# Hybrid attention and gated recurrence layer with top-2 routed experts

A Trainium2 kernel in Tile, and a series of changes to it. Each change is traced through the code, then its result is given.

The kernel projects normalised tokens on TensorE, mixes them with attention pairs and recurrent heads, adds the output projection to the residual, and routes each token to two of 32 experts. Router ranks place up to C = 104 tokens of each expert into `idx` and `tab`; every expert then gathers its rows from `mrows`, runs gate, up and down matmuls on high and low weight halves, and, for all but the final expert, adds its result to `out2` by indirect DMA. The list `steps` interleaves the first phase of one expert with the down projection of the one before, and a runtime loop handles experts that hold more than C tokens. Tiles come from tagged pools, and the framework derives semaphores from tile accesses and from the kernel's own `add_manual_dep` calls, while a pool slot is reused once all accessors of its old tile are done. A last pass normalises the rows of `out2`, with the rows of the final expert finished separately.

## The inputs

The reference program's inputs, by name, type and shape:

~~~text
x: float32 [1, 1024, 1024]
meta_tokens: float32 [16, 1024]
lb_logits: float32 [2, 512]
g_mix: float32 [1, 1024]
w_in: float32 [1, 1024, 3584]
sb_gain: float32 [1, 512]
hg_gain: float32 [1, 512]
w_out: float32 [1, 1024, 1024]
g_ffn: float32 [1, 1024]
w_router_group: float32 [1, 1024, 4]
b_router_group: float32 [1, 4]
w_router_expert: float32 [1, 1024, 32]
b_router_expert: float32 [1, 32]
w_expert_gate: float32 [1, 32, 1024, 512]
w_expert_up: float32 [1, 32, 1024, 512]
w_expert_down: float32 [1, 32, 512, 1024]
g_final: float32 [1024]
~~~

## The kernel

This version passes the check below. Parts that the changes do not touch are left out, as marked.

~~~python
from contextlib import ExitStack
import concourse.bass as bass
import concourse.tile as tile
from concourse import mybir
from concourse._compat import with_exitstack
F32 = mybir.dt.float32
F32R = mybir.dt.float32r
BF16 = mybir.dt.bfloat16
I32 = mybir.dt.int32
U32 = mybir.dt.uint32
AF = mybir.ActivationFunctionType
ALU = mybir.AluOpType
AX = mybir.AxisListType
PSUM = bass.MemoryType.PSUM
DRAM = bass.MemoryType.DRAM
P = 128
T = 1024
M = 16
W = M + T
NT = T // P
D = 1024
KD = D // P
EPS = 1e-6
def bcast(ap, n):
    return bass.AP(tensor=ap.tensor, offset=ap.offset, ap=[[0, P], [1, n]])
@with_exitstack
def kernel_body(
    ctx: ExitStack,
    tc: tile.TileContext,
    x: bass.AP,
    meta_tokens: bass.AP,
    lb_logits: bass.AP,
    g_mix: bass.AP,
    w_in: bass.AP,
    sb_gain: bass.AP,
    hg_gain: bass.AP,
    w_out: bass.AP,
    g_ffn: bass.AP,
    w_router_group: bass.AP,
    b_router_group: bass.AP,
    w_router_expert: bass.AP,
    b_router_expert: bass.AP,
    w_expert_gate: bass.AP,
    w_expert_up: bass.AP,
    w_expert_down: bass.AP,
    g_final: bass.AP,
    out: bass.AP,
):
    nc = tc.nc
# ... lines 50 to 52 left out
    def pool(name, bufs, side="left", **kw):
        return tc.tile_pool(name=name, bufs=bufs, side=side, reuse_waits="tile", **kw)
    const = ctx.enter_context(pool("const", 1))
    dram = ctx.enter_context(tc.tile_pool(name="dram", bufs=1, space=DRAM))
    psum = ctx.enter_context(tc.tile_pool(name="psum", bufs=2, space=PSUM))
    def after(first, then):
        tc.add_manual_dep(then.ins, first.ins.name, mybir.DependencyInfo(mybir.DependencyClass.Sync, mybir.DependencyReason.DATA), reason="pace")
    def bank(tag):
        return psum.tile([P, 512], F32, name=tag, tag=tag)
    def bank4(tag):
        return bank(tag).rearrange("p (a b) -> p a b", b=P)
    ones = const.tile([P, P], F32, name="ones")
    nc.vector.memset(ones, 1.0)
    ident = const.tile([P, P], F32, name="ident")
    nc.gpsimd.affine_select(ident, ones, pattern=[[1, P]], compare_op=ALU.is_equal, fill=0.0,
                            base=0, channel_multiplier=-1)
    small = const.tile([P, 18], F32, name="small")
    nc.vector.memset(small[:, 0:1], 0.0)
    nc.vector.memset(small[:, 1:17], -0.5)
    zero, mhalf = small[:, 0:1], small[:, 1:17]
    nc.scalar.activation(small[:, 17:18], zero, AF.Sigmoid)
    def mixed_rows(i, n):
        return mixed[i // 4].rearrange("(u p) d -> p u d", p=P)[:, i % 4:i % 4 + n, :]
    def rstd_of(pl, ss, n, count, tag, eng=nc.vector, **kw):
        np_ = ss.shape[0]
        v = pl.tile([P, 2, n], F32, name=tag, tag=tag, **kw)
        eng.tensor_scalar(v[:np_, 0, :], ss, 1.0 / count, EPS, op0=ALU.mult, op1=ALU.add)
        nc.gpsimd.tensor_tensor(v[:np_, 1, :], v[:np_, 0, :], mhalf[:np_, :n], op=ALU.pow)
        return v[:, 1, :]
    NE, NG, EG, C = 32, 4, 8, 104
    rt = ctx.enter_context(pool("rt", 1))
    iota = rt.tile([P, P], F32, name="iota")
    nc.gpsimd.iota(iota, pattern=[[1, P]], base=0, channel_multiplier=0, allow_small_or_imprecise_dtypes=True)
    tokb = rt.tile([P, NT], F32, name="tokb")
    nc.gpsimd.iota(tokb, pattern=[[P, NT]], base=-T, channel_multiplier=1, allow_small_or_imprecise_dtypes=True)
    eid = rt.tile([P, NT, 2], F32, name="eid")
    rank = rt.tile([P, NT, 2], F32, name="rank")
    gate = rt.tile([P, NT, 2], F32, name="gate")
    tab = rt.tile([P, 2, NE], F32, name="tab")
    idx = rt.tile([P, NE], I32, name="idx")
    cnt = rt.tile([P, NE], F32, name="cnt")
    mixed = [dram.tile([4 * P, D], F32, name=f"mixed{i}") for i in range(2)]
    mrows = dram.tile([T, D], F32, name="mrows")
    a_ctx, m_ctx, h_ctx, w_ctx = ExitStack(), ExitStack(), ExitStack(), ExitStack()
    apool = a_ctx.enter_context(pool("apool", 1, side="right"))
    aH = apool.tile([P, KD, W], F32R, name="aH")
    aL = apool.tile([P, KD, W], F32R, name="aL")
    mc = m_ctx.enter_context(pool("mc", 1))
    FULL = [(0, 346), (346, 348), (694, 346)]
    START = [(0, 272), (272, 384), (656, 384)]
    REAL = [(M, 512), (M + 512, 512)]
# ... lines 104 to 107 left out
    gm = att.tile([P, NT + 1, 4, 64], F32, name="gm", tag="av", bufs=1).rearrange("p a b c -> p (a b c)")[:, :D]
    def load_rows(i):
        n = M if i < 0 else P
        xt = att.tile([P, W], F32, name="xt", tag=("beta1", "keep")[i % 2], bufs=2)[:n, :D]
        nc.sync.dma_start(xt, meta_tokens if i < 0 else x2[P * i:P * i + P])
        return xt
    def norm_rows(i, xt):
        n = M if i < 0 else P
        c0 = 0 if i < 0 else M + P * i
        ss = att.tile([P, 1], F32, name="xss")[:n]
        xn = att.tile([P, W], F32, name="xn", tag=("kh", "kl")[i % 2])[:n, :D]
        nc.scalar.activation(xn, xt, AF.Square, accum_out=ss)
        r = rstd_of(att, ss, 1, D, "rx")[:n]
        nc.vector.scalar_tensor_tensor(xn, xt, r, gm[:n], op0=ALU.mult, op1=ALU.mult)
        for h in range(2):
            pt = bank4("tr")
# ... lines 124 to 129 left out
    def merge(*streams, until=None):
        live = list(streams)
        while live:
            st = min(live, key=lambda q: q[0])
            try:
                ns = next(st[1])
                st[0] = max(q[0] for q in live) + 1e-3 if ns is None else st[0] + ns / st[2]
            except StopIteration:
                live.remove(st)
                if st is until:
                    return
# ... lines 141 to 144 left out
    def load_block():
        col = next(blocks, None)
        if col is not None:
            at = (att, dict(tag="qs")) if raws else (wp, dict(bufs=1))
            raws.append((col, at[0].tile([P, KD, P], F32, name="wraw", **at[1])))
            nc.sync.dma_start(raws[-1][1], w_in_k[:, :, col:col + P])
    def split_block(eng=nc.vector):
        if raws:
            col, raw = raws.pop(0)
            hi = wp.tile([P, KD, P], F32R, name="whi")
            nc.scalar.activation(hi, raw, AF.Copy)
            lo = wp.tile([P, KD, P], F32R, name="wlo")
            eng.tensor_tensor(lo, raw, hi.bitcast(F32), op=ALU.subtract)
            halves.append((col, hi, lo))
    def project_chunk(hi, lo, c0, n, evac, at=None):
        ps = bank("pj")
        for k in range(KD):
            nc.tensor.matmul(ps[:, :n], lhsT=hi[:, k], rhs=aH[:, k, c0:c0 + n], start=k == 0, stop=False)
            nc.tensor.matmul(ps[:, :n], lhsT=hi[:, k], rhs=aL[:, k, c0:c0 + n], start=False, stop=False)
            nc.tensor.matmul(ps[:, :n], lhsT=lo[:, k], rhs=aH[:, k, c0:c0 + n], start=False, stop=k == KD - 1)
            if k == KD // 2 - 1:
                if at is not None:
                    at()
                yield 12 * 0.42 * n
        evac(c0, n, ps[:, :n])
        yield 12 * 0.42 * n
    def project(col, chunks, evac):
        got, hi, lo = halves.pop(0)
        assert got == col
        load_block()
        for ci, (c0, n) in enumerate(chunks):
            yield from project_chunk(hi, lo, c0, n, evac, split_block if ci == 1 else None)
# ... lines 177 to 191 left out
    wmeta = mc.tile([P, 2 * P], F32R, name="wmeta")
    nc.gpsimd.memset(wmeta.bitcast(F32), 0.0)
    sbg = mc.tile([P, 512], F32, name="sbg")
    hgg = mc.tile([P, 512], F32, name="hgg")
    def pair_tiles():
        QS = [att.tile([P, T], F32R, name=f"qs{h}", tag="qs") for h in range(2)]
        KH = [att.tile([P, W], F32R, name=f"kh{h}", tag="kh") for h in range(2)]
        KL = [att.tile([P, W], F32R, name=f"kl{h}", tag="kl") for h in range(2)]
        V = att.tile([P, NT + 1, 4, 64], F32R, name="av", bufs=1)
        return QS, KH, KL, V
    def pair_project(pr, QS, KH, KL, V, between):
        vs = stg.tile([P, NT + 1, P], F32, name="stg").rearrange("p a b -> p (a b)")
        def ev_v(c0, n, ps):
            nc.scalar.activation(vs[:, c0:c0 + n], ps, AF.Copy)
        def ev_k(c0, n, ps):
            for h in range(2):
                a, b = slice(64 * h, 64 * h + 64), slice(64 - 64 * h, 128 - 64 * h)
                c = slice(c0, c0 + n)
                nc.scalar.activation(KH[h][a, c], ps[a], AF.Copy)
                nc.vector.tensor_sub(KL[h][a, c], ps[a], KH[h][a, c].bitcast(F32))
                nc.scalar.activation(KH[h][b, c], ps[a], AF.Copy)
                nc.vector.tensor_copy(KL[h][b, c], KL[h][a, c].bitcast(F32))
        def ev_q(c0, n, ps):
            c = slice(c0 - M, c0 - M + n)
            for h in range(2):
                a, b = slice(64 * h, 64 * h + 64), slice(64 - 64 * h, 128 - 64 * h)
                nc.scalar.activation(QS[h][a, c], ps[a], AF.Copy)
                nc.vector.tensor_sub(QS[h][b, c], ps[a], QS[h][a, c].bitcast(F32))
# ... lines 220 to 242 left out
    def pair_attend(pr, QS, KH, KL, V, stored=None):
        beta = {}
        def weights(i, h):
            S = M + P * (i + 1)
            nch = -(-S // 512)
            cut = [(c * S // nch) // 2 * 2 for c in range(nch)] + [S]
            bt = beta[i, h] = att.tile([P, W - P * (1 - i % 2)], F32, name=f"beta{i % 2}", bufs=2)
            keep = att.tile([P, W + 1], F32, name="keep", bufs=2)
# ... lines 251 to 268 left out
        def turn_meta(p, h):
            pt = bank4("tr")
            for u in range(2):
                nc.tensor.transpose(pt[:M, u, :], beta[2 * p + u, h][:, 0:M], ident)
            t = wmeta.rearrange("p (u t) -> p u t", u=2)
            hi, lo = t[64 * h:64 * h + M], t[64 * h + 32:64 * h + 32 + M]
            nc.scalar.activation(hi, pt[:M, 0:2], AF.Copy)
            nc.vector.tensor_sub(lo, pt[:M, 0:2], hi.bitcast(F32))
        def turn(p, h, g):
            pt = bank4("tr")
            n = 3 if g == p else 4
            for q, (s, u) in enumerate(((0, 0), (0, 1), (1, 1)) if g == p else ((0, 0), (0, 1), (1, 0), (1, 1))):
                c = M + P * (2 * g + s)
                nc.tensor.transpose(pt[:, q, :], beta[2 * p + u, h][:, c:c + P], ident)
            hi = att.tile([P, 4, P], F32R, name="wH", bufs=2)
            lo = att.tile([P, 4, P], F32R, name="wL", bufs=2)
            nc.scalar.activation(hi[:, :n], pt[:, :n], AF.Copy)
            nc.vector.tensor_sub(lo[:, :n], pt[:, :n], hi[:, :n].bitcast(F32))
            return hi, lo
        def finish(o4, i0, G):
            o8 = o4[:, :G, :].rearrange("p b (h d) -> p (b h) d", d=64)
            y = att.tile([P, 2 * G, 64], F32, name="oy", bufs=1)
            nc.scalar.activation(y, o8, AF.Square)
            ss = att.tile([P, 8], F32, name="oss")
# ... lines 293 to 301 left out
        def mix(p, h, o, g, hi, lo):
            for t in (hi, lo):
                for s in range(2):
                    c, w = (slice(0, 2 * P), slice(2 * s, 2 * s + 2)) if s == 0 or g < p else (slice(P, 2 * P), slice(2, 3))
                    nc.tensor.matmul(o[:, c], lhsT=V[:, 2 * g + s + 1, 2 * h:2 * h + 2], rhs=t[:, w],
                                     start=g == 0 and s == 0 and t is hi, stop=False)
        pending, turning = iter(()), []
        units = [(p, h) for p in range(NT // 2) for h in range(2)]
        def turn_out(p, oT):
            nonlocal pending
            o4 = bank4("o")
            for u in range(2):
                nc.tensor.transpose(o4[:, u, :], oT[:, P * u:P * u + P], ident)
            pending = finish(o4, 2 * p, 2)
            next(pending)
# ... lines 317 to 319 left out
        for n, (p, h) in enumerate(units):
# ... lines 321 to 343 left out
            if h == 0:
                oT = att.tile([P, 2 * P], F32, name="oT", bufs=1)
# ... lines 346 to 360 left out
    lbt = mc.tile([8, P], F32, name="lbt")
# ... lines 362 to 364 left out
    lbs = mc.tile([P, 4, 4], F32, name="lbs")
# ... lines 366 to 371 left out
    scT = hgp.tile([P, NT, P], F32, name="scT")
    def make_masks(last):
        for B in (1, 2, 4, 8, 16):
            n = 64 // B
            m = mc.tile([P, n, B], F32, name=f"mask{B}")
# ... lines 377 to 381 left out
            if B in (4, 16):
                low = mc.tile([P, n, B], F32, name=f"low{B}")
# ... lines 384 to 387 left out
    def head_tiles():
        Q2 = hgp.tile([P, NT, 192], F32, name="Q2", tag="Q2")
        F = hgp.tile([P, W], F32, name="F", tag="F")
        kR = hgp.tile([P, W], F32, name="kR")
        V = hgp.tile([P, NT + 1, P], F32, name="hv")
        return Q2, F, kR, V
    def head_project(hd, Q2, F, kR, V):
        st = stg.tile([P, NT + 1, P], F32, name="stg").rearrange("p a b -> p (a b)")
        def ev_f(c0, n, ps):
            c = slice(c0, c0 + n)
            nc.scalar.activation(F[:, c], ps, AF.Sigmoid)
            nc.scalar.activation(kR[:, c], ps, AF.Sigmoid, scale=-1.0)
            nc.gpsimd.tensor_scalar(F[:, c], F[:, c], lbc[:, hd:hd + 1], lb[:, hd:hd + 1], op0=ALU.mult, op1=ALU.add)
            nc.gpsimd.tensor_scalar(kR[:, c], kR[:, c], lbc[:, hd:hd + 1], 1.0, op0=ALU.mult, op1=ALU.mult)
        def ev_i(c0, n, ps):
            nc.scalar.activation(st[:, c0:c0 + n], ps, AF.Copy)
        def ev_q(c0, n, ps):
            s = hgp.tile([P, 520], F32, name="hsg", tag="hsg", bufs=2)[:, :512]
            nc.scalar.activation(s, ps, AF.Sigmoid)
            c = (c0 - M) // P
            nc.vector.tensor_tensor(Q2[:, c:c + 4, 0:P], ps.rearrange("p (c t) -> p c t", t=P),
                                    s.rearrange("p (c t) -> p c t", t=P), op=ALU.mult)
# ... lines 410 to 448 left out
    def head_gate(hd, G):
        def ev_g(c0, n, ps):
            s = hgp.tile([P, 520], F32, name="hsg", tag="hsg", bufs=2)[:, :512]
            nc.scalar.activation(s, ps, AF.Sigmoid)
            nc.vector.tensor_tensor(s, ps, s, op=ALU.mult)
            c = (c0 - M) // P
            pt = bank4("tr")
            for u in range(4):
                nc.tensor.transpose(pt[:, u, :], s[:, P * u:P * u + P], ident)
            nc.vector.tensor_tensor(G[:, c:c + 4, :], pt, hgg[:, None, P * hd:P * hd + P].to_broadcast([P, 4, P]), op=ALU.mult)
        yield from project(3072 + P * hd, REAL, ev_g)
    def head_scores(qC, Q2, F, kR):
# ... lines 461 to 463 left out
        for B in (1, 2, 4, 8, 16, 32, 64):
# ... lines 465 to 476 left out
            elif B in (2, 8):
                z3 = hgp.tile([P, 3, T // 2], F32, name="Z3", tag="Q2")
# ... lines 479 to 513 left out
            Tn = hgp.tile([P, na], F32, name=f"T{2 * B}", **(dict(tag="hsg", bufs=2) if B == 1 else {}))
# ... lines 515 to 522 left out
    def head_out(hd, qC, Tb, kR, V, g_tile):
        KT = stg.tile([P, NT + 1, P], F32, name="stg")
# ... lines 525 to 527 left out
        Y = hgp.tile([P, NT, P], F32, name="hY", tag="Q2")
        for g in range(2):
            U = bank4("tr")
# ... lines 531 to 536 left out
            for u in range(4):
                c = 4 * g + u
                S2 = hgp.tile([P, P], F32, name="S", bufs=2)
# ... lines 540 to 543 left out
                S = S2
# ... lines 545 to 549 left out
            ss = hgp.tile([P, 4], F32, name="hss", bufs=2)
# ... lines 551 to 561 left out
    for u in range(4):
# ... lines 563 to 570 left out
        qC = hgp.tile([P, T], F32, name="qC")
        rest, g_tile = [], []
        def gate_block():
            g_tile.append(hgp.tile([P, NT, P], F32, name="hG", tag="F"))
            yield from head_gate(u, g_tile[0])
        def head_mix():
            Tb = yield from head_scores(qC, Q2, F, kR)
            rest.append(head_out(u, qC, Tb, kR, V, g_tile))
            if u < 3:
                yield from rest[0]
# ... lines 581 to 591 left out
    NA, NB_ = 10, 8
    ringB = ctx.enter_context(pool("ringB", NB_, side="right"))
    wop = o_ctx.enter_context(pool("wop", 2, side="right"))
    FIRST, THEN = (0, 1, 4, 5), (2, 3, 6, 7)
    wo = {q: [ringB.tile([P, 2, D], F32R, name=f"wo{q}{u}", tag="w") for u in range(2)] for q in (0, 2, 1)}
    def split_out(ks, tag):
        raw = {}
        for n, k in enumerate(ks + (None,)):
            if k is not None:
                raw[k] = wop.tile([P, D], F32, name="wraw", **tag)
# ... lines 602 to 609 left out
    def router_weights():
        nc.sync.dma_start(gff, bcast(g_ffn, D))
        nc.gpsimd.memset(wr, 0.0)
        nc.sync.dma_start(wr[:, :, :NG], w_router_group[0].rearrange("(k p) n -> p k n", p=P))
        nc.sync.dma_start(wr[:, :, 8:], w_router_expert[0].rearrange("(k p) n -> p k n", p=P))
        nc.sync.dma_start(rbias[:, :NG], bcast(b_router_group, NG))
        nc.sync.dma_start(rbias[:, 8:], bcast(b_router_expert, NE))
        nc.sync.dma_start(grow, g_ffn.rearrange("o (k p) -> (o k) p", p=P))
        gp = bank("tr")
        nc.tensor.transpose(gp[:, :KD], grow, ident[:KD, :KD])
        nc.scalar.activation(gcol[:, :, 0], gp[:, :KD], AF.Copy)
        nc.gpsimd.tensor_tensor(wr, wr, gcol.to_broadcast([P, KD, 8 + NE]), op=ALU.mult)
    def load_mixed(i, k0):
        mx_t = wop.tile([P, 2, 2 * P], F32, name="mxt")
        nc.sync.dma_start(mx_t, mixed_rows(i, 1)[:, 0].rearrange("p (a c) -> p a c", a=2)[:, :, P * k0:P * k0 + 2 * P])
        return mx_t
    def load_sum(i, src):
        ht = wop.tile([P, D], F32, name="ht")
        nc.sync.dma_start(ht, src[P * i:P * i + P])
        return ht
    def turn_mixed(mx_t):
        mH = wop.tile([P, 4, P], F32R, name="mH")
        mL = wop.tile([P, 4, P], F32R, name="mL")
        pt = bank4("tr")
        for k in range(4):
            nc.tensor.transpose(pt[:, k, :], mx_t[:, k // 2, k % 2 * P:k % 2 * P + P], ident)
        nc.scalar.activation(mH, pt, AF.Copy)
        nc.vector.tensor_sub(mL, pt, mH.bitcast(F32))
        return mH, mL
    def half(h, ks, mH, mL, ht):
        hps = bank("pj")
        c = slice(512 * h, 512 * h + 512)
        for k, j in enumerate(ks):
            hi, lo = (w[:, j % 2, c] for w in wo[j // 2])
            nc.tensor.matmul(hps, lhsT=mH[:, k], rhs=hi, start=k == 0, stop=False)
            nc.tensor.matmul(hps, lhsT=mH[:, k], rhs=lo, start=False, stop=False)
            nc.tensor.matmul(hps, lhsT=mL[:, k], rhs=hi, start=False, stop=k == 3)
        nc.vector.tensor_add(ht[:, c], hps, ht[:, c])
        return 2600
    rings = [None, ringB]
    def piece(shape, n):
        return rings[0 if 2 <= n % (NA + NB_) < 2 + NA else 1].tile(shape, F32, name="w", tag="w")
    FLY = [1]
    flying = []
    def paced(t, src):
        flying.append(nc.sync.dma_start(t, src))
        if len(flying) > FLY[0]:
            after(flying[-1 - FLY[0]], flying[-1])
    def load_piece(sel, part, n):
        if part < 4:
            j, w = part // 2, (w_expert_gate, w_expert_up)[part % 2]
            t = piece([P, 4, 512], n)
            paced(t, w[0, sel].rearrange("o (p k) n -> p (o k) n", p=P)[:, 4 * j:4 * j + 4, :])
        else:
            j = part - 4
            t = piece([P, 2, D], n)
            paced(t, w_expert_down[0, sel].rearrange("o (p k) n -> p (o k) n", p=P)[:, 2 * j:2 * j + 2, :])
        return t
    pieces = []
    def load_until(n):
        while len(pieces) < min(n, 6 * NE):
            e, part = divmod(len(pieces), 6)
            pieces.append(load_piece(slice(e, e + 1), part, len(pieces)))
    def route(i, rp, r):
        V = nc.vector
        lg = wk.tile([P, 8 + NE], F32, name="lg", bufs=1)
        V.scalar_tensor_tensor(lg, rp[:, :8 + NE], r, rbias, op0=ALU.mult, op1=ALU.add)
        gl8, le = lg[:, :8], lg[:, 8:].rearrange("p (g e) -> p g e", g=NG)
        gm8 = wk.tile([P, 8], F32, name="gm8")
        V.max(gm8, gl8)
        gi = wk.tile([P, 8], U32, name="gi")
        V.max_index(gi, gm8, gl8)
        out_of = wk.tile([P, NG], F32, name="outof", bufs=1)
        V.tensor_tensor(out_of, iota[:, :NG], gi[:, 0:1].to_broadcast([P, NG]), op=ALU.not_equal)
        V.scalar_tensor_tensor(le, out_of[:, :, None].to_broadcast([P, NG, EG]), -3.0e38, le, op0=ALU.mult, op1=ALU.add)
        e8 = wk.tile([P, 8], F32, name="e8")
        V.max(e8, lg[:, 8:])
        ei = wk.tile([P, 8], U32, name="ei")
        V.max_index(ei, e8, lg[:, 8:])
        A = wk.tile([P, 2, NE], F32, name="A", bufs=1)
        V.tensor_tensor(A, iota[:, None, :NE].to_broadcast([P, 2, NE]), ei[:, 0:2, None].to_broadcast([P, 2, NE]), op=ALU.is_equal)
        As = wk.tile([P, NE], F32R, name="As", bufs=1)
        V.tensor_add(As, A[:, 0, :], A[:, 1, :])
        return A, As, (gl8, gm8, e8, ei)
    def gates(i, A, gl8, gm8, e8, ei):
        V = nc.vector
        d = wk.tile([P, NG], F32, name="gd", bufs=1)
        V.tensor_scalar(d, gl8[:, :NG], gm8[:, 0:1], None, op0=ALU.subtract)
        dv = wk.tile([P, 2], F32, name="dv")
        V.tensor_sub(dv[:, 0:1], e8[:, 0:1], e8[:, 1:2])
        V.tensor_sub(dv[:, 1:2], e8[:, 1:2], e8[:, 0:1])
        sp = wk.tile([P, NG], F32, name="gsp", bufs=1)
        sn = wk.tile([P, NG], F32, name="gsn", bufs=1)
        nc.scalar.activation(sp, d, AF.Sigmoid)
        nc.scalar.activation(sn, d, AF.Sigmoid, scale=-1.0)
        nc.scalar.activation(dv, dv, AF.Sigmoid)
        V.tensor_copy(eid[:, i, :], ei[:, 0:2])
        V.reciprocal(sn, sn)
        pg = wk.tile([P, 2], F32, name="pg")
        V.tensor_tensor(sp, sp, sn, op=ALU.mult)
        V.tensor_reduce(pg[:, 0:1], sp, axis=AX.X, op=ALU.add)
        V.reciprocal(pg[:, 1:2], pg[:, 0:1])
        V.tensor_scalar(gate[:, i, :], dv, pg[:, 1:2], None, op0=ALU.mult)
        gv = wk.tile([P, 2, NE], F32, name="gv", bufs=1)
        V.tensor_tensor(gv, A, gate[:, i, :, None].to_broadcast([P, 2, NE]), op=ALU.mult)
        return gv
    def place(i, A, As, at):
        V = nc.vector
        rp = bank("tr")
        nc.tensor.matmul(rp[:, :NE], lhsT=ones, rhs=asum, start=True, stop=False)
        nc.tensor.matmul(rp[:, :NE], lhsT=tri, rhs=As, start=False, stop=True)
        tv = wk.tile([P, 2, NE], F32R, name="tv", bufs=1)
        V.tensor_scalar(tv, A, tokb[:, i:i + 1], None, op0=ALU.mult)
        jk = wk.tile([P, 2, NE], F32, name="rj", bufs=1)
        V.tensor_tensor(jk, A, rp[:, None, :NE].to_broadcast([P, 2, NE]), op=ALU.mult)
        V.tensor_reduce(rank[:, i, :], jk, axis=AX.X, op=ALU.add)
        ohs = wk.tile([P, 2, C], F32R, name="soh", bufs=1)
        V.tensor_tensor(ohs, iota[:, None, :C].to_broadcast([P, 2, C]), rank[:, i, :, None].to_broadcast([P, 2, C]), op=ALU.is_equal)
        if i < NT - 1:
            gv = gates(i, A, *at)
            V.tensor_add(asum, asum, As.bitcast(F32))
        yield 900
        tp = bank("tr")
        for j in range(2):
            nc.tensor.matmul(tp[:C, :NE], lhsT=ohs[:, j], rhs=tv[:, j], start=j == 0, stop=j == 1)
        if i == 0:
            V.tensor_copy(tab[:C, 0, :], tp[:C, :NE])
        elif i < NT - 1:
            V.tensor_add(tab[:C, 0, :], tab[:C, 0, :], tp[:C, :NE])
        else:
            V.scalar_tensor_tensor(idx[:C], tp[:C, :NE], float(T), tab[:C, 0, :], op0=ALU.add, op1=ALU.add)
            gv = gates(i, A, *at)
            V.tensor_add(asum, asum, As.bitcast(F32))
        gp = bank("tr")
        for j in range(2):
            nc.tensor.matmul(gp[:C, :NE], lhsT=ohs[:, j].bitcast(F32), rhs=gv[:, j], start=j == 0, stop=j == 1)
        if i == 0:
            V.tensor_copy(tab[:C, 1, :], gp[:C, :NE])
        else:
            V.tensor_add(tab[:C, 1, :], tab[:C, 1, :], gp[:C, :NE])
        yield 430
    NF = 4
    ready = []
    def out_project():
        units = [(i, 0) for i in range(NF, NT)] + [(i, j) for i in range(NF) for j in range(2)] + [(i, 1) for i in range(NF, NT)]
        def norm(i, ht, mt, ss):
            if i < NT - 1:
                nc.gpsimd.dma_start(out2[P * i:P * i + P], ht)
            v = wk.tile([P, 2], F32, name="rm")
            nc.vector.tensor_scalar(v[:, 0:1], ss[:, 0:1], ss[:, 1:2], EPS, op0=ALU.add, op1=ALU.add)
            nc.gpsimd.tensor_tensor(v[:, 1:2], v[:, 0:1], mhalf[:, 0:1], op=ALU.pow)
            r = v[:, 1:2]
            nc.vector.scalar_tensor_tensor(mt, ht.rearrange("t (p k) -> t k p", k=KD), r, gff.rearrange("t (p k) -> t k p", k=KD),
                                           op0=ALU.mult, op1=ALU.mult)
            nc.gpsimd.dma_start(mrows[P * i:P * i + P, :], mt.rearrange("t k p -> t (k p)"))
            if i == NT - 1:
                nc.gpsimd.dma_start(out2[P * i:P * i + P], ht)
            return r
        def turn_h(ht, hT, h):
            pt = bank4("tr")
            for k in range(4):
                nc.tensor.transpose(pt[:, k, :], ht[:, (4 * h + k) * P:(4 * h + k + 1) * P], ident)
            nc.scalar.activation(hT[:, 4 * h:4 * h + 4, :], pt, AF.Copy)
        def logits(rp, hT, h):
            for k in range(4 * h, 4 * h + 4):
                nc.tensor.matmul(rp[:, :8 + NE], lhsT=hT[:, k, :], rhs=wr[:, k, :], start=k == 0, stop=k == KD - 1)
        def sums_of(u):
            i, j = units[u]
            return load_sum(i, x2 if j == 0 else out2) if j == 0 or i >= NF else ht
# ... lines 779 to 782 left out
        for u, (i, j) in enumerate(units):
# ... lines 784 to 791 left out
                load_until(min(len(pieces) + 2, NA + (2 if (0 in [v[1] for v in units[u:]]) else 6)))
            yield half(0, ks, *mHL, ht)
            if j == 1:
                mt = wk.tile([P, KD, P], F32, name="mt", bufs=2)
                ss = wk.tile([P, 2], F32, name="ss2")
                sq = mt.rearrange("t k p -> t (k p)")
                nc.scalar.activation(sq[:, :512], ht[:, :512], AF.Square, scale=D ** -0.5, accum_out=ss[:, 0:1])
            if was:
                hT = wop.tile([P, KD, P], F32, name="mT", bufs=1)
                rp = bank("tr")
                for h in range(2):
                    turn_h(was[1], hT, h)
                    yield 440
                for h in range(2):
                    logits(rp, hT, h)
                    yield 850
                placing = place(was[0], *route(was[0], rp, was[2]))
# ... lines 809 to 813 left out
            else:
                hT = wop.tile([P, KD, P], F32, name="mT", bufs=1)
                turn_h(ht, hT, 0)
            for ns in placing:
                yield ns
                break
            if not more:
                rp = bank("z")
                logits(rp, hT, 0)
            yield half(1, ks, *mHL, ht)
            if j == 1:
                nc.scalar.activation(sq[:, 512:], ht[:, 512:], AF.Square, scale=D ** -0.5, accum_out=ss[:, 1:2])
            yield from placing
            if not more:
                turn_h(ht, hT, 1)
                logits(rp, hT, 1)
            if j == 1:
                was = i, ht, norm(i, ht, mt, ss)
            elif i >= NF:
                nc.gpsimd.dma_start(out2[P * i:P * i + P], ht)
# ... lines 834 to 836 left out
        cps = bank("tr")
        nc.tensor.matmul(cps[:, :NE], lhsT=ones, rhs=asum, start=True, stop=True)
        nc.vector.tensor_copy(cnt, cps[:, :NE])
    def all_sums():
        for ns in split_out(FIRST, dict(tag="ht", bufs=2)):
# ... lines 842 to 849 left out
        router_weights()
        ready.append(True)
        yield from sums
    side = [last[0], all_sums(), 45000]
    hout = [last[0], rest[0], 42000]
    merge(last, side, hout, until=hout)
    h_ctx.close()
    wk = o_ctx.enter_context(pool("wk", 2, side="right"))
    wo[3] = [wk.tile([P, 2, D], F32R, name=f"wo3{u}", bufs=1) for u in range(2)]
    gff = wk.tile([P, D], F32, name="gff", bufs=1)
    wr = wk.tile([P, KD, 8 + NE], F32, name="wr", bufs=1)
    rbias = wk.tile([P, 8 + NE], F32, name="rbias", bufs=1)
    nc.vector.memset(rbias, -3.0e38)
    gcol = wk.tile([P, KD, 1], F32, name="gcol", bufs=1)
    grow = wk.tile([KD, P], F32, name="grow", bufs=1)
    tri = wk.tile([P, P], F32R, name="tri", bufs=1)
    nc.gpsimd.affine_select(tri, ones, pattern=[[1, P]], compare_op=ALU.is_gt, fill=0.0, base=0, channel_multiplier=-1)
    asum = wk.tile([P, NE], F32, name="asum", bufs=1)
    nc.vector.memset(asum, 0.0)
    merge(last, side, until=last)
    m_ctx.close()
# ... lines 871 to 874 left out
    o_ctx.close()
    ex = ctx.enter_context(pool("ex", 1))
    NX = 2
    xgs = [ex.tile([P, D], F32, name=f"xg{u}") for u in range(NX)]
    for t in xgs:
        nc.scalar.activation(t, zero.to_broadcast([P, D]), AF.Copy)
    spl = ctx.enter_context(pool("spl", 3))
    def gather(dst, src, ix):
        nc.gpsimd.indirect_dma_start(out=dst, out_offset=None, in_=src,
                                     in_offset=bass.IndirectOffsetOnAxis(ap=ix, axis=0),
                                     bounds_check=T - 1, oob_is_err=False)
    def expert_tokens(xg):
        for h in range(2):
            pt = bank4("tr")
            for k in range(4):
                nc.tensor.transpose(pt[:, k, :C], xg[:C, (4 * h + k) * P:(4 * h + k + 1) * P], ident[:C, :C])
            yield h, pt[:, :, :C]
    def gather_in(e):
        gather(xgs[e % NX][:C], mrows[:, :], idx[:C, e:e + 1])
    def expert_in(e):
        mH, mL = [], []
        for h, pt in expert_tokens(xgs[e % NX]):
            mH.append(ex.tile([P, 4, C], F32R, name=f"emH{h}", bufs=2))
            mL.append(ex.tile([P, 4, C], F32R, name=f"emL{h}", bufs=2))
            nc.scalar.activation(mH[h], pt, AF.Copy)
            nc.vector.tensor_sub(mL[h], pt, mH[h].bitcast(F32))
        if e + NX < NE:
            gather_in(e + NX)
        return mH, mL
    def split(w):
        wh = spl.tile([P, 2, 512], F32R, name="wh")
        wl = spl.tile([P, 2, 512], F32R, name="wl")
        nc.scalar.activation(wh, w, AF.Copy)
        nc.vector.tensor_sub(wl, w, wh.bitcast(F32))
        return wh, wl
    def hidden(gps, ups, **kw):
        hb = ex.tile([P, 4, P], F32, name="hb", **kw)[:C]
        nc.scalar.activation(hb, gps.rearrange("t (p k) -> t k p", k=4), AF.Silu)
        nc.vector.tensor_tensor(hb, ups.rearrange("t (p k) -> t k p", k=4), hb, op=ALU.mult)
        return hb
    def turn_hidden(hb):
        pt = bank4("tr")
        for k in range(4):
            nc.tensor.transpose(pt[:, k, :C], hb[:, k, :], ident[:C, :C])
        return pt[:, :, :C]
    def add_rows(y, ix):
        nc.gpsimd.indirect_dma_start(out=out2, out_offset=bass.IndirectOffsetOnAxis(ap=ix, axis=0), in_=y, in_offset=None,
                                     bounds_check=T - 1, oob_is_err=False, compute_op=ALU.add)
    def three(ps, aH, aL, wh, wl, k, last):
        for u in range(2):
            hi, lo = (t[(k + u) // 4][:, (k + u) % 4] for t in (aH, aL))
            nc.tensor.matmul(ps, lhsT=hi, rhs=wh[:, u], start=k + u == 0, stop=False)
            nc.tensor.matmul(ps, lhsT=hi, rhs=wl[:, u], start=False, stop=False)
            nc.tensor.matmul(ps, lhsT=lo, rhs=wh[:, u], start=False, stop=k + u == last)
    steps = []
    for e in range(NE + 1):
        at = (2, 3, 4, 5) if e < NE - 1 else (1, 1, 2, 2)
        for c in range(8):
            if e < NE:
                steps.append((True, e, c))
            if e > 0:
                steps += [(False, e - 1, d) for d in range(4) if at[d] == c]
    AHEAD = 2
    halves = []
    for e in range(NX):
        gather_in(e)
    mHL = [expert_in(0)]
    live = {}
    def run_steps(upto):
        for n in range(live.get("n", 0), min(upto + AHEAD, len(steps) + AHEAD)):
            live["n"] = n + 1
            if n < len(steps):
                first, e, c = steps[n]
                if first:
                    w = pieces[6 * e + 2 * (c // 4) + c % 2][:, 2 * (c // 2 % 2):2 * (c // 2 % 2) + 2, :]
                else:
                    w = pieces[6 * e + 4 + c % 2][:, :, 512 * (c // 2):512 * (c // 2) + 512]
                halves.append(split(w))
            if n >= AHEAD:
                step(*steps[n - AHEAD], *halves.pop(0))
    def step(first, e, c, wh, wl):
        if first:
            if c == 0:
                live["g"], live["u"] = bank("pj")[:C], bank("z")[:C]
                load_until(min(6 * e + NA + NB_, 6 * NE))
            if c == 4 and e + 1 < NE:
                mHL.append(expert_in(e + 1))
            three(live["gu"[c % 2]], *mHL[e], wh, wl, 2 * (c // 2), KD - 1)
            if c == 7:
                live["hb"] = hidden(live["g"], live["u"])
            if (c == 1 - (e == NE - 1) and 0 < e) or (c == 7 and e == NE - 1):
                pt = turn_hidden(live["hb"])
                hH = live["hH"] = ex.tile([P, 4, C], F32R, name="hH")
                hL = live["hL"] = ex.tile([P, 4, C], F32R, name="hL")
                nc.scalar.activation(hH, pt, AF.Copy)
                nc.vector.tensor_sub(hL, pt, hH.bitcast(F32))
        else:
            if c == 0:
                live["y"] = ex.tile([P, D], F32, name="y", bufs=2)[:C]
            if c % 2 == 0:
                live["yps"] = bank("o")[:C]
            three(live["yps"], [live["hH"]], [live["hL"]], wh, wl, 2 * (c % 2), 3)
            if c % 2 == 1:
                h = slice(256 * (c - 1), 256 * (c - 1) + 512)
                nc.scalar.activation(live["y"][:, h], live["yps"], AF.Copy, scale=tab[:C, 1, e:e + 1])
            if c == 3 and e < NE - 1:
                add_rows(live["y"], idx[:C, e:e + 1])
    run_steps(12)
    most = rt.tile([P, 1], F32, name="most")
    nc.vector.tensor_reduce(most, cnt, axis=AX.X, op=ALU.max)
    mosti = rt.tile([P, 1], I32, name="mosti")
    nc.vector.tensor_copy(mosti, most)
    biggest = nc.values_load(mosti[0:1, 0:1], min_val=0, max_val=T)
    run_steps(steps.index((True, NE - 1, 0)))
    NR = -(-T // C) - 1
    NB = NR * NE
    with tc.If(biggest > C):
        bb = ex.tile([P, 2, NR, NE], F32, name="bb", tag="emL0", bufs=2)
        nc.gpsimd.iota(bb[:, 0], pattern=[[C, NR], [0, NE]], base=C, channel_multiplier=0, allow_small_or_imprecise_dtypes=True)
        nc.gpsimd.iota(bb[:, 1], pattern=[[0, NR], [1, NE]], base=0, channel_multiplier=0, allow_small_or_imprecise_dtypes=True)
        flags = xgs[(NE - 1) % NX].bitcast(I32)[:, :2 * NR * NE].rearrange("p (a r e) -> p a r e", a=2, r=NR)
        nc.vector.tensor_tensor(flags[:, 0], cnt[:, None, :].to_broadcast([P, NR, NE]), bb[:, 0], op=ALU.is_gt)
        nc.vector.tensor_copy(flags[:, 1], bb[:, 1])
        bf = bb.rearrange("p a r e -> p a (r e)")
        fl = flags.rearrange("p a r e -> p a (r e)")
        flying.clear()
        with tc.For_i(0, NB, 1) as b:
            wanted = nc.values_load(fl[0:1, 0, bass.ds(b, 1)], min_val=0, max_val=1)
            with tc.If(wanted > 0):
                ev = nc.values_load(fl[0:1, 1, bass.ds(b, 1)], min_val=0, max_val=NE - 1,
                                    engines=[mybir.EngineType.SP])
                cur = ex.tile([P, 2], F32, name="cur")
                nc.vector.tensor_copy(cur, bf[:, :, bass.ds(b, 1)].rearrange("p a b -> p (a b)"))
                mine = ex.tile([P, 2, NT * 2], F32, name="mine")
                nc.vector.tensor_scalar(mine[:, 0], eid.rearrange("p i j -> p (i j)"), cur[:, 1:2], None, op0=ALU.is_equal)
                nc.vector.tensor_scalar(mine[:, 1], rank.rearrange("p i j -> p (i j)"), cur[:, 0:1], None, op0=ALU.subtract)
                tp = bank("pj")
                for q in range(2 * NT):
                    i, j = divmod(q, 2)
                    oh = ex.tile([P, C], F32, name="boh", bufs=2)
                    nc.vector.tensor_scalar(oh, iota[:, :C], mine[:, 1, q:q + 1], mine[:, 0, q:q + 1], op0=ALU.is_equal, op1=ALU.mult)
                    mv = ex.tile([P, 2], F32, name="bmv", bufs=2)
                    nc.vector.tensor_copy(mv[:, 0:1], tokb[:, i:i + 1])
                    nc.vector.tensor_copy(mv[:, 1:2], gate[:, i, j:j + 1])
                    nc.tensor.matmul(tp[:C, 0:2], lhsT=oh, rhs=mv, start=q == 0, stop=q == 2 * NT - 1)
                bt = ex.tile([P, 2], F32, name="bt")
                nc.vector.tensor_copy(bt[:C], tp[:C, :2])
                bi = ex.tile([P, 1], I32, name="bi")
                nc.vector.tensor_scalar(bi[:C], bt[:C, 0:1], float(T), None, op0=ALU.add)
                ws = [load_piece(bass.ds(ev, 1), part, 6 * NE + part) for part in range(6)]
                mT = [ex.tile([P, 4, C], F32, name=f"emT{h}", tag=f"emH{h}", bufs=2) for h in range(2)]
                gather(xgs[NE % NX][:C], mrows[:, :], bi[:C, 0:1])
                for h, pt in expert_tokens(xgs[NE % NX]):
                    nc.scalar.activation(mT[h], pt, AF.Copy)
                gps, ups = bank("pj")[:C], bank("z")[:C]
                for k in range(KD):
                    for q, ps in ((0, gps), (1, ups)):
                        nc.tensor.matmul(ps, lhsT=mT[k // 4][:, k % 4], rhs=ws[2 * (k // 4) + q][:, k % 4, :], start=k == 0, stop=k == KD - 1)
                hT = ex.tile([P, 4, C], F32, name="hT", tag="hH")
                nc.scalar.activation(hT, turn_hidden(hidden(gps, ups, tag="y", bufs=2)), AF.Copy)
                y = ex.tile([P, D], F32, name="y", bufs=2)[:C]
                for h in range(2):
                    c = slice(512 * h, 512 * h + 512)
                    yps = bank("o")[:C]
                    for k in range(4):
                        nc.tensor.matmul(yps, lhsT=hT[:, k, :], rhs=ws[4 + k // 2][:, k % 2, c], start=k == 0, stop=k == 3)
                    nc.scalar.activation(y[:, c], yps, AF.Copy, scale=bt[:C, 1:2])
                add_rows(y, bi[:C, 0:1])
    run_steps(len(steps))
    z = piece([P, 2, D], 6 * NE + 6)
    own = idx[:C, NE - 1:NE]
    nc.gpsimd.memset(z[:, 0], 0.0)
    gather(z[:C, 0], out2, own)
    gfi = piece([P, D], 6 * NE + 7)
    nc.sync.dma_start(gfi, bcast(g_final, D))
    def last_norm(z, n):
        ss = ex.tile([P, 1], F32, name="fss", bufs=4)[:n]
        nc.scalar.activation(z[:n, 1], z[:n, 0], AF.Square, accum_out=ss)
        r = rstd_of(ex, ss, 1, D, "rf", nc.gpsimd, bufs=4)
        nc.vector.scalar_tensor_tensor(z[:n, 0], z[:n, 0], r[:n], gfi[:n], op0=ALU.mult, op1=ALU.mult)
    zs = []
    for i in range(NT):
        zs.append(piece([P, 2, D], 6 * NE + 8 + i))
        nc.sync.dma_start(zs[i][:, 0], out2[P * i:P * i + P])
    for i in range(NT):
        last_norm(zs[i], P)
        nc.sync.dma_start(out2[P * i:P * i + P], zs[i][:, 0])
    nc.vector.tensor_add(z[:C, 0], z[:C, 0], live["y"])
    last_norm(z, C)
    nc.gpsimd.indirect_dma_start(out=out2, out_offset=bass.IndirectOffsetOnAxis(ap=own, axis=0), in_=z[:C, 0], in_offset=None,
                                 bounds_check=T - 1, oob_is_err=False)
_INS = ['x', 'meta_tokens', 'lb_logits', 'g_mix', 'w_in', 'sb_gain', 'hg_gain', 'w_out', 'g_ffn',
        'w_router_group', 'b_router_group', 'w_router_expert', 'b_router_expert',
        'w_expert_gate', 'w_expert_up', 'w_expert_down', 'g_final']
_OUTS = [((1, 1024, 1024), 'float32')]
def kernel(**inputs):
# ... lines 1071 to 1077 left out
    for name in _INS:
        a = _np.ascontiguousarray(inputs[name])
        arrays[f"in_{name}_dram"] = a
        args.append(nc.dram_tensor(f"in_{name}_dram", a.shape, _mybir.dt.from_np(a.dtype), kind="ExternalInput").ap())
    for i, (shape, dtype) in enumerate(_OUTS):
        dt = _mybir.dt.from_np(_np.dtype(dtype))
        args.append(nc.dram_tensor(f"out_{i}_dram", shape, dt, kind="ExternalOutput").ap())
# ... lines 1085 to 1090 left out
~~~

## The check

Each version is built for the chip and then run in the instruction-level simulator with its race detector on. The run must end, and the outputs must be finite and agree with the reference within bounds. A version can fail by a data race (a PSUM bank conflict among them), a semaphore race, a deadlock, NaN or inf, wrong values, a read of memory that it has not written, or a refusal by the build. The simulator fills memory that was never written with NaN and refuses most reads of bytes that still belong to an earlier tile. Tile gives a tile its slot at its first write; tiles of one tag take their slots in the order in which the code first writes them, while other ready work may be reordered; a deadlock over slots is found when the kernel is built.

## Change 1, to the kernel above

~~~diff
--- before.py
+++ after.py
@@ -79,7 +79,7 @@
         eng.tensor_scalar(v[:np_, 0, :], ss, 1.0 / count, EPS, op0=ALU.mult, op1=ALU.add)
         nc.gpsimd.tensor_tensor(v[:np_, 1, :], v[:np_, 0, :], mhalf[:np_, :n], op=ALU.pow)
         return v[:, 1, :]
-    NE, NG, EG, C = 32, 4, 8, 104
+    NE, NG, EG, C = 32, 4, 8, 96
     rt = ctx.enter_context(pool("rt", 1))
     iota = rt.tile([P, P], F32, name="iota")
     nc.gpsimd.iota(iota, pattern=[[1, P]], base=0, channel_multiplier=0, allow_small_or_imprecise_dtypes=True)
@@ -724,7 +724,7 @@
         V.tensor_tensor(jk, A, rp[:, None, :NE].to_broadcast([P, 2, NE]), op=ALU.mult)
         V.tensor_reduce(rank[:, i, :], jk, axis=AX.X, op=ALU.add)
         ohs = wk.tile([P, 2, C], F32R, name="soh", bufs=1)
-        V.tensor_tensor(ohs, iota[:, None, :C].to_broadcast([P, 2, C]), rank[:, i, :, None].to_broadcast([P, 2, C]), op=ALU.is_equal)
+        V.tensor_tensor(ohs, slot[:, None, :].to_broadcast([P, 2, C]), rank[:, i, :, None].to_broadcast([P, 2, C]), op=ALU.is_equal)
         if i < NT - 1:
             gv = gates(i, A, *at)
             V.tensor_add(asum, asum, As.bitcast(F32))
@@ -864,6 +864,15 @@
     grow = wk.tile([KD, P], F32, name="grow", bufs=1)
     tri = wk.tile([P, P], F32R, name="tri", bufs=1)
     nc.gpsimd.affine_select(tri, ones, pattern=[[1, P]], compare_op=ALU.is_gt, fill=0.0, base=0, channel_multiplier=-1)
+    slot = wk.tile([P, C], F32, name="slot", bufs=1)
+    near = slot[:, :64].rearrange("p (e d c b) -> p e c d b", e=2, d=4, c=2)
+    for e in range(2):
+        for c in range(2):
+            nc.gpsimd.iota(near[:, e, c], pattern=[[2, 4], [16 if e == c else 8, 4]], base=c if e == c else 64 + c, channel_multiplier=0,
+                           allow_small_or_imprecise_dtypes=True)
+    nc.gpsimd.iota(slot[:, 64:].rearrange("p (d b) -> p d b", b=4), pattern=[[1, 8], [16, 4]], base=8, channel_multiplier=0,
+                   allow_small_or_imprecise_dtypes=True)
+    nc.vector.tensor_scalar(idx[C:], ones[C:, :NE], float(T), None, op0=ALU.mult)
     asum = wk.tile([P, NE], F32, name="asum", bufs=1)
     nc.vector.memset(asum, 0.0)
     merge(last, side, until=last)
@@ -890,7 +899,7 @@
                 nc.tensor.transpose(pt[:, k, :C], xg[:C, (4 * h + k) * P:(4 * h + k + 1) * P], ident[:C, :C])
             yield h, pt[:, :, :C]
     def gather_in(e):
-        gather(xgs[e % NX][:C], mrows[:, :], idx[:C, e:e + 1])
+        gather(xgs[e % NX], mrows[:, :], idx[:, e:e + 1])
     def expert_in(e):
         mH, mL = [], []
         for h, pt in expert_tokens(xgs[e % NX]):
@@ -970,15 +979,15 @@
                 nc.vector.tensor_sub(hL, pt, hH.bitcast(F32))
         else:
             if c == 0:
-                live["y"] = ex.tile([P, D], F32, name="y", bufs=2)[:C]
+                live["y"] = ex.tile([P, D], F32, name="y", bufs=2)
             if c % 2 == 0:
                 live["yps"] = bank("o")[:C]
             three(live["yps"], [live["hH"]], [live["hL"]], wh, wl, 2 * (c % 2), 3)
             if c % 2 == 1:
                 h = slice(256 * (c - 1), 256 * (c - 1) + 512)
-                nc.scalar.activation(live["y"][:, h], live["yps"], AF.Copy, scale=tab[:C, 1, e:e + 1])
+                nc.scalar.activation(live["y"][:C, h], live["yps"], AF.Copy, scale=tab[:C, 1, e:e + 1])
             if c == 3 and e < NE - 1:
-                add_rows(live["y"], idx[:C, e:e + 1])
+                add_rows(live["y"], idx[:, e:e + 1])
     run_steps(12)
     most = rt.tile([P, 1], F32, name="most")
     nc.vector.tensor_reduce(most, cnt, axis=AX.X, op=ALU.max)
@@ -989,13 +998,13 @@
     NR = -(-T // C) - 1
     NB = NR * NE
     with tc.If(biggest > C):
-        bb = ex.tile([P, 2, NR, NE], F32, name="bb", tag="emL0", bufs=2)
-        nc.gpsimd.iota(bb[:, 0], pattern=[[C, NR], [0, NE]], base=C, channel_multiplier=0, allow_small_or_imprecise_dtypes=True)
-        nc.gpsimd.iota(bb[:, 1], pattern=[[0, NR], [1, NE]], base=0, channel_multiplier=0, allow_small_or_imprecise_dtypes=True)
+        bb = [ex.tile([P, NR, NE], F32, name=f"bb{u}", tag=f"emL{u}", bufs=2) for u in range(2)]
+        nc.gpsimd.iota(bb[0], pattern=[[C, NR], [0, NE]], base=C, channel_multiplier=0, allow_small_or_imprecise_dtypes=True)
+        nc.gpsimd.iota(bb[1], pattern=[[0, NR], [1, NE]], base=0, channel_multiplier=0, allow_small_or_imprecise_dtypes=True)
         flags = xgs[(NE - 1) % NX].bitcast(I32)[:, :2 * NR * NE].rearrange("p (a r e) -> p a r e", a=2, r=NR)
-        nc.vector.tensor_tensor(flags[:, 0], cnt[:, None, :].to_broadcast([P, NR, NE]), bb[:, 0], op=ALU.is_gt)
-        nc.vector.tensor_copy(flags[:, 1], bb[:, 1])
-        bf = bb.rearrange("p a r e -> p a (r e)")
+        nc.vector.tensor_tensor(flags[:, 0], cnt[:, None, :].to_broadcast([P, NR, NE]), bb[0], op=ALU.is_gt)
+        nc.vector.tensor_copy(flags[:, 1], bb[1])
+        bf = [t.rearrange("p r e -> p (r e)") for t in bb]
         fl = flags.rearrange("p a r e -> p a (r e)")
         flying.clear()
         with tc.For_i(0, NB, 1) as b:
@@ -1004,7 +1013,8 @@
                 ev = nc.values_load(fl[0:1, 1, bass.ds(b, 1)], min_val=0, max_val=NE - 1,
                                     engines=[mybir.EngineType.SP])
                 cur = ex.tile([P, 2], F32, name="cur")
-                nc.vector.tensor_copy(cur, bf[:, :, bass.ds(b, 1)].rearrange("p a b -> p (a b)"))
+                for u in range(2):
+                    nc.vector.tensor_copy(cur[:, u:u + 1], bf[u][:, bass.ds(b, 1)])
                 mine = ex.tile([P, 2, NT * 2], F32, name="mine")
                 nc.vector.tensor_scalar(mine[:, 0], eid.rearrange("p i j -> p (i j)"), cur[:, 1:2], None, op0=ALU.is_equal)
                 nc.vector.tensor_scalar(mine[:, 1], rank.rearrange("p i j -> p (i j)"), cur[:, 0:1], None, op0=ALU.subtract)
@@ -1059,7 +1069,7 @@
     for i in range(NT):
         last_norm(zs[i], P)
         nc.sync.dma_start(out2[P * i:P * i + P], zs[i][:, 0])
-    nc.vector.tensor_add(z[:C, 0], z[:C, 0], live["y"])
+    nc.vector.tensor_add(z[:C, 0], z[:C, 0], live["y"][:C])
     last_norm(z, C)
     nc.gpsimd.indirect_dma_start(out=out2, out_offset=bass.IndirectOffsetOnAxis(ap=own, axis=0), in_=z[:C, 0], in_offset=None,
                                  bounds_check=T - 1, oob_is_err=False)
~~~

This change lowers C to 96, fills ohs from a permuted slot table, splits bb into two tiles, and makes the per-expert gather and add_rows cover 128 partitions, with idx[C:] set to T. Two things are to be checked: whether slot holds every rank below C exactly once, and whether every row of live["y"] that add_rows reads has been written in that tile.

The four fills of `near` write 16 values each. Where e == c the base is c and the steps are 2 and 16, which gives 0–7, 16–23, 32–39 and 48–55. Where they differ the base is 64 + c and the steps are 2 and 8, which gives 64–95. The last iota, `pattern=[[1, 8], [16, 4]], base=8`, gives 8–15, 24–31, 40–47 and 56–63. These are 96 values, each rank below C once.

The tile `live["y"]` has 128 partitions, and the activations into `live["y"][:C, h]` write rows 0 to 95, 512 columns at c == 1 and 512 at c == 3. The pool `ex` opens after `o_ctx.close()`, on space that earlier tiles used. At step (False, 0, 3), `add_rows(live["y"], idx[:, e:e + 1])` reads all 128 rows.

Rows 96 to 127, 4096 bytes each, were never written in this tile, so the simulator refuses the read. Their index is 1024, above `bounds_check=T - 1`, so a chip would add nothing from them; only the simulator's rule is broken.

Verdict: it reads memory that it has not written, or goes out of bounds.

Result: the version read memory that it had not written, or went out of bounds.

~~~text
RuntimeError: Attempt to read data for sbuf tensor y_7996 (id: 990) accessed memory that's potentially conflicting with
  - hv_4168 (line 392, id: 440)
  - wr_6043 (line 860, id: 647)
  - rbias_6044 (line 861, id: 648)
  - gcol_6046 (line 863, id: 649)
  - tri_6048 (line 865, id: 651)
  - slot_6050 (line 867, 
~~~

## Change 2, to the kernel above

~~~diff
--- before.py
+++ after.py
@@ -79,7 +79,7 @@
         eng.tensor_scalar(v[:np_, 0, :], ss, 1.0 / count, EPS, op0=ALU.mult, op1=ALU.add)
         nc.gpsimd.tensor_tensor(v[:np_, 1, :], v[:np_, 0, :], mhalf[:np_, :n], op=ALU.pow)
         return v[:, 1, :]
-    NE, NG, EG, C = 32, 4, 8, 104
+    NE, NG, EG, C = 32, 4, 8, 96
     rt = ctx.enter_context(pool("rt", 1))
     iota = rt.tile([P, P], F32, name="iota")
     nc.gpsimd.iota(iota, pattern=[[1, P]], base=0, channel_multiplier=0, allow_small_or_imprecise_dtypes=True)
@@ -724,7 +724,7 @@
         V.tensor_tensor(jk, A, rp[:, None, :NE].to_broadcast([P, 2, NE]), op=ALU.mult)
         V.tensor_reduce(rank[:, i, :], jk, axis=AX.X, op=ALU.add)
         ohs = wk.tile([P, 2, C], F32R, name="soh", bufs=1)
-        V.tensor_tensor(ohs, iota[:, None, :C].to_broadcast([P, 2, C]), rank[:, i, :, None].to_broadcast([P, 2, C]), op=ALU.is_equal)
+        V.tensor_tensor(ohs, slot[:, None, :].to_broadcast([P, 2, C]), rank[:, i, :, None].to_broadcast([P, 2, C]), op=ALU.is_equal)
         if i < NT - 1:
             gv = gates(i, A, *at)
             V.tensor_add(asum, asum, As.bitcast(F32))
@@ -864,6 +864,15 @@
     grow = wk.tile([KD, P], F32, name="grow", bufs=1)
     tri = wk.tile([P, P], F32R, name="tri", bufs=1)
     nc.gpsimd.affine_select(tri, ones, pattern=[[1, P]], compare_op=ALU.is_gt, fill=0.0, base=0, channel_multiplier=-1)
+    slot = wk.tile([P, C], F32, name="slot", bufs=1)
+    near = slot[:, :64].rearrange("p (e d c b) -> p e c d b", e=2, d=4, c=2)
+    for e in range(2):
+        for c in range(2):
+            nc.gpsimd.iota(near[:, e, c], pattern=[[2, 4], [16 if e == c else 8, 4]], base=c if e == c else 64 + c, channel_multiplier=0,
+                           allow_small_or_imprecise_dtypes=True)
+    nc.gpsimd.iota(slot[:, 64:].rearrange("p (d b) -> p d b", b=4), pattern=[[1, 8], [16, 4]], base=8, channel_multiplier=0,
+                   allow_small_or_imprecise_dtypes=True)
+    nc.vector.tensor_scalar(idx[C:], ones[C:, :NE], float(T), None, op0=ALU.mult)
     asum = wk.tile([P, NE], F32, name="asum", bufs=1)
     nc.vector.memset(asum, 0.0)
     merge(last, side, until=last)
@@ -878,6 +887,7 @@
     xgs = [ex.tile([P, D], F32, name=f"xg{u}") for u in range(NX)]
     for t in xgs:
         nc.scalar.activation(t, zero.to_broadcast([P, D]), AF.Copy)
+    ys = [ex.tile([P, D], F32, name=f"y{u}") for u in range(2)]
     spl = ctx.enter_context(pool("spl", 3))
     def gather(dst, src, ix):
         nc.gpsimd.indirect_dma_start(out=dst, out_offset=None, in_=src,
@@ -890,7 +900,7 @@
                 nc.tensor.transpose(pt[:, k, :C], xg[:C, (4 * h + k) * P:(4 * h + k + 1) * P], ident[:C, :C])
             yield h, pt[:, :, :C]
     def gather_in(e):
-        gather(xgs[e % NX][:C], mrows[:, :], idx[:C, e:e + 1])
+        gather(xgs[e % NX], mrows[:, :], idx[:, e:e + 1])
     def expert_in(e):
         mH, mL = [], []
         for h, pt in expert_tokens(xgs[e % NX]):
@@ -907,8 +917,7 @@
         nc.scalar.activation(wh, w, AF.Copy)
         nc.vector.tensor_sub(wl, w, wh.bitcast(F32))
         return wh, wl
-    def hidden(gps, ups, **kw):
-        hb = ex.tile([P, 4, P], F32, name="hb", **kw)[:C]
+    def hidden(gps, ups, hb):
         nc.scalar.activation(hb, gps.rearrange("t (p k) -> t k p", k=4), AF.Silu)
         nc.vector.tensor_tensor(hb, ups.rearrange("t (p k) -> t k p", k=4), hb, op=ALU.mult)
         return hb
@@ -961,7 +970,7 @@
                 mHL.append(expert_in(e + 1))
             three(live["gu"[c % 2]], *mHL[e], wh, wl, 2 * (c // 2), KD - 1)
             if c == 7:
-                live["hb"] = hidden(live["g"], live["u"])
+                live["hb"] = hidden(live["g"], live["u"], ex.tile([P, 4, P], F32, name="hb")[:C])
             if (c == 1 - (e == NE - 1) and 0 < e) or (c == 7 and e == NE - 1):
                 pt = turn_hidden(live["hb"])
                 hH = live["hH"] = ex.tile([P, 4, C], F32R, name="hH")
@@ -970,15 +979,17 @@
                 nc.vector.tensor_sub(hL, pt, hH.bitcast(F32))
         else:
             if c == 0:
-                live["y"] = ex.tile([P, D], F32, name="y", bufs=2)[:C]
+                live["y"] = ys[e % 2]
             if c % 2 == 0:
                 live["yps"] = bank("o")[:C]
             three(live["yps"], [live["hH"]], [live["hL"]], wh, wl, 2 * (c % 2), 3)
             if c % 2 == 1:
                 h = slice(256 * (c - 1), 256 * (c - 1) + 512)
-                nc.scalar.activation(live["y"][:, h], live["yps"], AF.Copy, scale=tab[:C, 1, e:e + 1])
+                nc.scalar.activation(live["y"][:C, h], live["yps"], AF.Copy, scale=tab[:C, 1, e:e + 1])
             if c == 3 and e < NE - 1:
-                add_rows(live["y"], idx[:C, e:e + 1])
+                add_rows(live["y"], idx[:, e:e + 1])
+    for t in ys:
+        nc.scalar.activation(t[C:], zero[C:].to_broadcast([P - C, D]), AF.Copy)
     run_steps(12)
     most = rt.tile([P, 1], F32, name="most")
     nc.vector.tensor_reduce(most, cnt, axis=AX.X, op=ALU.max)
@@ -1031,15 +1042,15 @@
                     for q, ps in ((0, gps), (1, ups)):
                         nc.tensor.matmul(ps, lhsT=mT[k // 4][:, k % 4], rhs=ws[2 * (k // 4) + q][:, k % 4, :], start=k == 0, stop=k == KD - 1)
                 hT = ex.tile([P, 4, C], F32, name="hT", tag="hH")
-                nc.scalar.activation(hT, turn_hidden(hidden(gps, ups, tag="y", bufs=2)), AF.Copy)
-                y = ex.tile([P, D], F32, name="y", bufs=2)[:C]
+                nc.scalar.activation(hT, turn_hidden(hidden(gps, ups, ys[1][:C, :512].rearrange("p (a b) -> p a b", b=P))), AF.Copy)
+                y = ys[0]
                 for h in range(2):
                     c = slice(512 * h, 512 * h + 512)
                     yps = bank("o")[:C]
                     for k in range(4):
                         nc.tensor.matmul(yps, lhsT=hT[:, k, :], rhs=ws[4 + k // 2][:, k % 2, c], start=k == 0, stop=k == 3)
-                    nc.scalar.activation(y[:, c], yps, AF.Copy, scale=bt[:C, 1:2])
-                add_rows(y, bi[:C, 0:1])
+                    nc.scalar.activation(y[:C, c], yps, AF.Copy, scale=bt[:C, 1:2])
+                add_rows(y[:C], bi[:C, 0:1])
     run_steps(len(steps))
     z = piece([P, 2, D], 6 * NE + 6)
     own = idx[:C, NE - 1:NE]
@@ -1059,7 +1070,7 @@
     for i in range(NT):
         last_norm(zs[i], P)
         nc.sync.dma_start(out2[P * i:P * i + P], zs[i][:, 0])
-    nc.vector.tensor_add(z[:C, 0], z[:C, 0], live["y"])
+    nc.vector.tensor_add(z[:C, 0], z[:C, 0], live["y"][:C])
     last_norm(z, C)
     nc.gpsimd.indirect_dma_start(out=out2, out_offset=bass.IndirectOffsetOnAxis(ap=own, axis=0), in_=z[:C, 0], in_offset=None,
                                  bounds_check=T - 1, oob_is_err=False)
~~~

This change lowers C to 96 with a permuted slot table, widens the per-expert gather and add_rows to 128 partitions, and replaces the y tiles by two fixed ys buffers with zeroed rows C:. Two things are to be checked: whether ys rows C: are written before any add_rows reads them, and whether the overflow loop uses ys only while neither holds a value still needed.

The loop `for t in ys:` stands ahead of `run_steps(12)`, and every `step` is traced inside `run_steps`. It writes rows 96 to 127 over all D columns, which also gives each buffer its slot. The first `add_rows` is step (False, 0, 3), position 17 of `steps`; by then the activations at c == 1 and c == 3 have filled rows 0 to 95. Later writes touch `[:C]` only, so the zeros stay, and every 128-row read is of written bytes. The index 1024 in `idx[C:]` exceeds 1023.

The call `run_steps(steps.index((True, NE - 1, 0)))` issues all steps ahead of (True, 31, 0). Expert 29's down steps sit at c = 2 to 5 of expert 30, so its `add_rows` is issued. Expert 30's first down step comes at c = 1 of expert 31, after the loop.

Neither buffer then holds an unfinished sum, and DMA reads still pending are accessors that the loop's writes wait for. Expert 30's `live["hb"]`, read at (True, 31, 0), is a separate tile.

Verdict: it passes the check.

Result: the version passed the check.

## Change 3, on top of change 2

~~~diff
--- before.py
+++ after.py
@@ -1000,13 +1000,13 @@
     NR = -(-T // C) - 1
     NB = NR * NE
     with tc.If(biggest > C):
-        bb = ex.tile([P, 2, NR, NE], F32, name="bb", tag="emL0", bufs=2)
-        nc.gpsimd.iota(bb[:, 0], pattern=[[C, NR], [0, NE]], base=C, channel_multiplier=0, allow_small_or_imprecise_dtypes=True)
-        nc.gpsimd.iota(bb[:, 1], pattern=[[0, NR], [1, NE]], base=0, channel_multiplier=0, allow_small_or_imprecise_dtypes=True)
+        bb = [ex.tile([P, NR, NE], F32, name=f"bb{u}", tag=f"emL{u}", bufs=2) for u in range(2)]
+        nc.gpsimd.iota(bb[0], pattern=[[C, NR], [0, NE]], base=C, channel_multiplier=0, allow_small_or_imprecise_dtypes=True)
+        nc.gpsimd.iota(bb[1], pattern=[[0, NR], [1, NE]], base=0, channel_multiplier=0, allow_small_or_imprecise_dtypes=True)
         flags = xgs[(NE - 1) % NX].bitcast(I32)[:, :2 * NR * NE].rearrange("p (a r e) -> p a r e", a=2, r=NR)
-        nc.vector.tensor_tensor(flags[:, 0], cnt[:, None, :].to_broadcast([P, NR, NE]), bb[:, 0], op=ALU.is_gt)
-        nc.vector.tensor_copy(flags[:, 1], bb[:, 1])
-        bf = bb.rearrange("p a r e -> p a (r e)")
+        nc.vector.tensor_tensor(flags[:, 0], cnt[:, None, :].to_broadcast([P, NR, NE]), bb[0], op=ALU.is_gt)
+        nc.vector.tensor_copy(flags[:, 1], bb[1])
+        bf = [t.rearrange("p r e -> p (r e)") for t in bb]
         fl = flags.rearrange("p a r e -> p a (r e)")
         flying.clear()
         with tc.For_i(0, NB, 1) as b:
@@ -1015,7 +1015,8 @@
                 ev = nc.values_load(fl[0:1, 1, bass.ds(b, 1)], min_val=0, max_val=NE - 1,
                                     engines=[mybir.EngineType.SP])
                 cur = ex.tile([P, 2], F32, name="cur")
-                nc.vector.tensor_copy(cur, bf[:, :, bass.ds(b, 1)].rearrange("p a b -> p (a b)"))
+                for u in range(2):
+                    nc.vector.tensor_copy(cur[:, u:u + 1], bf[u][:, bass.ds(b, 1)])
                 mine = ex.tile([P, 2, NT * 2], F32, name="mine")
                 nc.vector.tensor_scalar(mine[:, 0], eid.rearrange("p i j -> p (i j)"), cur[:, 1:2], None, op0=ALU.is_equal)
                 nc.vector.tensor_scalar(mine[:, 1], rank.rearrange("p i j -> p (i j)"), cur[:, 0:1], None, op0=ALU.subtract)
~~~

This change splits bb into two tiles under the tags emL0 and emL1 and fills cur with one copy from each. Two things are to be checked: whether each bb tile can take a slot of its tag without displacing an mL tile that a later step reads, and whether cur still holds the base rank in column 0 and the expert number in column 1.

Each `expert_in` writes one tile of `emL0` and one of `emL1`, both with `bufs=2`. The call for expert 31 is made in step (True, 30, 4), and `e + 1 < NE` admits none after it. Before the `If`, all steps ahead of (True, 31, 0) are issued, including the eight that read `mHL[30]`. In each tag one slot then holds expert 31's tile and the other holds expert 30's, whose readers are all in the stream. Each `bb` tile, the 33rd of its tag, takes the latter slot once those matmuls are done. With NR = 10 it needs 10·32·4 = 1280 bytes against 4·96·4 = 1536, so it fits.

At b = 32r + e, `bb[0]` holds 96(r + 1) and `bb[1]` holds e. The two copies move one [P, 1] column each into `cur[:, u:u + 1]`, ahead of both `mine` instructions. Those subtract `cur[:, 0:1]` from `rank` and compare `eid` with `cur[:, 1:2]`, so column 0 is the base rank and column 1 the expert.

Verdict: it passes the check.

Result: the version passed the check.

## Change 4, on top of change 3

~~~diff
--- before.py
+++ after.py
@@ -988,8 +988,6 @@
                 nc.scalar.activation(live["y"][:C, h], live["yps"], AF.Copy, scale=tab[:C, 1, e:e + 1])
             if c == 3 and e < NE - 1:
                 add_rows(live["y"], idx[:, e:e + 1])
-    for t in ys:
-        nc.scalar.activation(t[C:], zero[C:].to_broadcast([P - C, D]), AF.Copy)
     run_steps(12)
     most = rt.tile([P, 1], F32, name="most")
     nc.vector.tensor_reduce(most, cnt, axis=AX.X, op=ALU.max)
~~~

This change removes the two activations that zero rows C: of the ys buffers before run_steps(12). Two things are to be checked: whether idx[C:] holds an index beyond bounds_check for every expert, so that those rows never reach out2, and whether every byte of ys that add_rows reads over 128 partitions has been written since ys took its slots.

The line `nc.vector.tensor_scalar(idx[C:], ones[C:, :NE], float(T), None, op0=ALU.mult)` writes 1024 into rows 96 to 127 of all 32 columns, and `place` writes `idx[:C]`. The limit in `add_rows` is `bounds_check=T - 1`, which is 1023, with `oob_is_err=False`. Those rows therefore never reach `out2`, for any expert.

The buffers `ys` are [P, D] tiles of `ex`, a pool opened after `o_ctx.close()` on space that earlier tiles used. For expert 0 the buffer is `ys[0]`. Its first write is the activation of step (False, 0, 1) into `live["y"][:C, h]`, 512 columns of rows 0 to 95; step (False, 0, 3) writes the other 512 columns of the same rows, then calls `add_rows(live["y"], idx[:, e:e + 1])`.

That DMA takes 128 rows as its source. Rows 96 to 127, 32·4096 = 131072 bytes, have had no write since the slot was taken, so the simulator refuses the read. On a chip the index would discard them; only the simulator's rule is broken.

Verdict: it reads memory that it has not written, or goes out of bounds.

Result: the version read memory that it had not written, or went out of bounds.

~~~text
RuntimeError: Attempt to read data for sbuf tensor y0_7795 (id: 945) accessed memory that's potentially conflicting with
  - wo30_6040 (line 858, id: 644)
  - wo31_6041 (line 858, id: 645)
~~~

## Change 5, to the kernel above

~~~diff
--- before.py
+++ after.py
@@ -792,7 +792,7 @@
                 load_until(min(len(pieces) + 2, NA + (2 if (0 in [v[1] for v in units[u:]]) else 6)))
             yield half(0, ks, *mHL, ht)
             if j == 1:
-                mt = wk.tile([P, KD, P], F32, name="mt", bufs=2)
+                mt = wk.tile([P, KD, P], F32, name="mt", bufs=1)
                 ss = wk.tile([P, 2], F32, name="ss2")
                 sq = mt.rearrange("t k p -> t (k p)")
                 nc.scalar.activation(sq[:, :512], ht[:, :512], AF.Square, scale=D ** -0.5, accum_out=ss[:, 0:1])
~~~

This change cuts the mt tag in out_project from two buffers to one, so successive row blocks share a single slot. Two things are to be checked: whether every access to one mt, including the mrows DMA in norm, precedes the next mt's first write in the code, and whether that write's wait for the slot closes no cycle with the ht, ss2 and placing work.

Eight units have j == 1, so eight `mt` tiles pass through the slot. One tile is written by the Square into `sq[:, :512]`, by the Square into `sq[:, 512:]` and by `scalar_tensor_tensor` in `norm`, and is read by the `mrows` DMA there. The tuple `was = i, ht, norm(i, ht, mt, ss)` keeps `ht` and `r`, not `mt`. All four accesses thus stand before the next unit's first Square.

That Square waits for the previous `mrows` DMA. The DMA needs `scalar_tensor_tensor`, which needs `ht`, both columns of `ss` and the GpSimd `pow`, all traced earlier. The Trainium skill, "PSUM — Partial Sum Buffer", states that ScalarE's queue is strict FIFO, so the waiting Square holds back the ScalarE work queued behind it, which may include the copy in `turn_h(was[1], hT, h)` and the Sigmoids in `gates`. The DMA needs neither.

In units (4, 1) to (7, 1) `placing` starts between the two Squares and ends after the second, but `place` and `route` take `r`, `rp` and tiles of other tags. The added wait points backwards in the code, and no cycle closes.

Verdict: it passes the check.

Result: the version passed the check.
